# A change to a kernel

A Trainium2 kernel in raw Bass. Each change is traced through the code before it is run; then its result is given, and at the end why.

## The inputs

From the reference program:

~~~python
D_MODEL = 1024
BATCH = 1
SEQ = 128
DEPTH = 2
DEC_BATCH = 1
DEC_SEQ = 256
PAST_LEN = 128
GRID_W = 64
N_HEADS = 8
N_KV_HEADS = 4
HEAD_DIM = 64
KV_GROUP = N_HEADS // N_KV_HEADS
ROPE_THETA = 10000.0
Q_BLOCK = 128
ATTN_Q_W = N_HEADS * HEAD_DIM
ATTN_KV_W = N_KV_HEADS * HEAD_DIM
GMLP_GROUPS = 4
GMLP_CHUNK = 128
GMLP_GROUP_W = 128
GMLP_W = GMLP_GROUPS * GMLP_GROUP_W
DN_HEADS = 4
DN_DK = 128
DN_DV = 128
DN_W = DN_HEADS * DN_DV
DN_CHUNK = 64
CONV_K = 5
N_DIR = 2
N_BRANCH = 3
BRANCH_W = 512
IN_SIZES = (ATTN_Q_W, ATTN_KV_W, ATTN_KV_W, GMLP_W, GMLP_W, 3 * DN_W, N_DIR * DN_HEADS, N_DIR * DN_HEADS, DN_W, N_BRANCH * D_MODEL)
IN_W = sum(IN_SIZES)
FFN_DIM = 2816
N_EXPERTS = 8
TOP_K = 2
EXPERT_DIM = 1408
N_MOD = 6
EPS = 1e-6
kernel_name = 'hybrid_diffusion_prefix_trunk_step'
~~~

The reference program's inputs, by name, type and shape:

~~~text
x_prompt: float32 [1, 128, 1024]
x_sample: float32 [1, 256, 1024]
cache_attn_k: float32 [1, 2, 128, 4, 64]
cache_attn_v: float32 [1, 2, 128, 4, 64]
state_delta: float32 [1, 2, 2, 4, 128, 128]
c: float32 [1, 1024]
c_ctx: float32 [1024]
ada_w: float32 [2, 1024, 6144]
ada_b: float32 [2, 6144]
norms: float32 [2, 4, 1024]
w_in: float32 [2, 1024, 7184]
qk_norm: float32 [2, 2, 64]
gmlp_norm: float32 [2, 512]
gmlp_ws: float32 [2, 4, 128, 128]
gmlp_bs: float32 [2, 4, 128]
dn_conv: float32 [2, 5, 1536]
dn_a_log: float32 [2, 2, 4]
dn_dt_bias: float32 [2, 2, 4]
dn_norm: float32 [2, 128]
w_branch: float32 [2, 3, 512, 1024]
w_out: float32 [2, 1024, 1024]
ffn_w_gate: float32 [1, 1024, 2816]
ffn_w_up: float32 [1, 1024, 2816]
ffn_w_down: float32 [1, 2816, 1024]
moe_router: float32 [1, 1024, 8]
moe_w_gate: float32 [1, 8, 1024, 1408]
moe_w_up: float32 [1, 8, 1024, 1408]
moe_w_down: float32 [1, 8, 1408, 1024]
~~~

## The kernel

This version passes the check below. Parts that the changes do not touch are left out, as marked.

~~~python
import math
from contextlib import ExitStack
import numpy as np
import concourse.bass as bass
from concourse import mybir
F32 = mybir.dt.float32
F32R = mybir.dt.float32r
BF16 = mybir.dt.bfloat16
U32 = mybir.dt.uint32
I32 = mybir.dt.int32
ALU = mybir.AluOpType
ACT = mybir.ActivationFunctionType
AX = mybir.AxisListType
P = 128
D = 1024
KT = D // P
# ... lines 17 to 23 left out
CHUNK = 64
CONV_K = 5
FFN = 2816
NE, ED = 8, 1408
EPS = 1e-6
TOP_K, SLOTS = 2, P
SIDE, REST = 64, 6
VISITS = ((0, None), (1, 0), (None, 1), (2, 2), (None, 3), (3, None))
N_SIDE = 1 + max(s for _, s in VISITS if s is not None)
N_FIX = NE - sum(item is None for item, _ in VISITS)
FIRST = 1 + max(item for item, _ in VISITS if item is not None)
MAX_ITEMS = N_FIX + REST
NI = MAX_ITEMS + 1 + N_SIDE * SIDE // SLOTS
# ... lines 37 to 47 left out
FG, FE = FFN // P, ED // P
C_QA, C_KA, C_U, C_V, C_DN, C_BA, C_Z, C_GATE = 0, 512, 1024, 1536, 2048, 3584, 3600, 4112
NSLOT = 4
SLOT = 4096
# ... lines 52 to 55 left out
T_QKV, T_BA, T_A, T_BT, T_UV, T_G, T_Z = 0, 12, 13, 19, 20, 26, 50
# ... lines 57 to 121 left out
def build(nc, cst_d, x_prompt, x_sample, cache_k, cache_v, state_in, c, c_ctx, ada_w, ada_b, norms, w_in, qk_norm,
# ... lines 123 to 125 left out
    with ctx:
# ... lines 127 to 138 left out
        H = sb_at("hT", KT * TOK)
# ... lines 140 to 146 left out
        rows = sb("rowsT", 64 + 96 + 24 + 120)
        modv = sb("modv", DEPTH * 96)
        sm = sb("small", SMALL)
        def v3(ap, a):
            return ap.rearrange("p (a b) -> p a b", a=a)
# ... lines 152 to 162 left out
        ident, inclL, inclU, same, ones = (cst[:, i * P:(i + 1) * P] for i in range(5))
# ... lines 164 to 205 left out
        CH = slice(0, CHUNK), slice(CHUNK, P)
        def lane_bank(b, x, half=0):
# ... lines 208 to 257 left out
        xslots, yslots = (nc.dram_tensor(n, (NI * SLOTS, D), F32, kind="Internal").ap() for n in ("xslots", "yslots"))
        xg_hi, xg_lo = (v3(gt_split(f"xg_{p}", KT * SLOTS), KT) for p in ("hi", "lo"))
        ehid_hi, ehid_lo = (v3(gt_split(f"ehid_{p}", FE * SLOTS), FE) for p in ("hi", "lo"))
        ehid, esg = gt(512), gt(512)
        ytok, xs = gt(D), gt(D)
        side_y = gt(512)
# ... lines 264 to 266 left out
        before, item = v3(route[:, 2 * P:2 * P + NE * NE], NE), route[:, 2 * P + NE * NE:2 * P + NE * NE + NI]
# ... lines 268 to 284 left out
        side_x, side_ht = v3(H[:, 0:SIDE * KT], KT), v3(H[:, 512:512 + SIDE * FE], FE)
        side_h, side_sg, side_xs = H[:, 1216:1472], H[:, 1472:1728], H[0:SIDE, 1728:1728 + D]
# ... lines 287 to 318 left out
        banks = ctx.enter_context(nc.psum_tensor("bank", [P, 8 * 512], F32))
        B = [banks[:, 512 * i:512 * (i + 1)] for i in range(8)]
# ... lines 321 to 323 left out
        S = {n: sem(n) for n in PER}
        (cst_in, mask_in, rows_in, x_in, bf_ok, rt_mm, rt_ev, side_out, sc_ok, ada_mm, ada_ev, ada_t, ada_cp, mod_ok, lw_in, cache_in, parked,
         unparked, kv_out, st_out, st_in, y_out, gu_g, gu_u, gu_s, gu_f, gu_hi, gu_h, w_hi, w_lo, down_mm, rl_mm, rl_e, ht_mm, ht_ev, route_in,
         ots_full, mw_hi, mv_lo, th_mm, hh_ok, hl_ok, ga_lo, mg_mm, msg_ok, mh_ok, ga_mm, ga_ev, dn_mm, yt_ok,
         route_ok, s_zero, zero_out, rows0, rows1, rows2, xs_in, ys_out, y_a, y_s, xo_ev, sp_turn, act_step, dve_step, pool_step) = (sem(n) for n in (
            "cst_in mask_in rows_in x_in bf_ok rt_mm rt_ev side_out sc_ok ada_mm ada_ev ada_t ada_cp mod_ok lw_in cache_in parked "
            "unparked kv_out st_out st_in y_out gu_g gu_u gu_s gu_f gu_hi gu_h w_hi w_lo down_mm rl_mm rl_e ht_mm ht_ev route_in "
            "ots_full mw_hi mv_lo th_mm hh_ok hl_ok ga_lo mg_mm msg_ok mh_ok ga_mm ga_ev dn_mm yt_ok "
            "route_ok s_zero zero_out rows0 rows1 rows2 xs_in ys_out y_a y_s xo_ev sp_turn act_step dve_step pool_step").split())
        H_BANK = (0, 1, 3, 4, 5, 7)
        moved = (rows0, rows1, rows2)
# ... lines 335 to 342 stand in the diff
            n_item, n_side = VISITS[v + 1] if v + 1 < len(VISITS) else (FIRST, None)
            rows_v = ["rows"] if n_side is not None else []
            hidden_v = [(side_v, b) for b in range(3)] if side_v is not None else []
            turns += hidden_v[0:2] + [("rows", n_side)] * len(rows_v) + hidden_v[2:] if item_v is None else hidden_v + [("rows", n_side)] * len(rows_v)
        def side_bank(s, b):
            alone = [item for item, x in VISITS if x == s][0] is None
            return B[((0, 1, 0) if alone else (4, 5, 4))[b]]
        def side_cols(b, y):
            return 256 if b < M_BLK - 1 or y == 0 else b_width(b) - 256
        def side_pieces(b):
            n = side_cols(b, 1)
            return [(slice(0, P), slice(0, n))] + ([(CH[0], slice(n, 256))] if n < 256 else [])
        def turned(*key):
            return FG + turns.index(key) + 1
        def side_done(s, j):
# ... lines 358 to 363 stand in the diff
            return sum(s is not None for _, s in VISITS[:v])
        def rows_in_by(v):
            n_item, n_side = following(v)
            items = [x for x, _ in VISITS[1:v + 1] + ((n_item, n_side),) if x is not None]
            sides = [x for _, x in VISITS[1:v + 1] + ((n_item, n_side),) if x is not None]
            return 16 * len(items) + 16 * len(sides)
        def visit_of(i):
            return VISITS.index([x for x in VISITS if x[0] == i][0]) if isinstance(i, int) and i < FIRST else i + NE - N_FIX
# ... lines 372 to 393 left out
        M_GU, M_DN, M_SLOT = 6, 4, 5
# ... lines 395 to 455 left out
        def ff_rows(u):
            return range(4 * u, min(4 * u + 4, FG))
# ... lines 458 to 461 left out
        def ff_parts(j):
            u = at_ring("ff", j)
            r0, h0 = slot(u) * SLOT, slot(u + 1) * SLOT
            n, parts = (KT * 256, 2) if j < FF_GU else (len(ff_rows(j - FF_GU)) * D, 1)
            return [(ring[:, r0 + g * n:r0 + (g + 1) * n], ringS[:, h0 + g * n:h0 + (g + 1) * n],
                     ringS[:, r0 + g * n:r0 + (g + 1) * n]) for g in range(parts)]
# ... lines 468 to 470 left out
        for v, (item_v, s) in enumerate(VISITS):
            ahead_v = [(following(v)[1], j) for j in range(2)] if wide_next(v) else []
            if item_v is None:
                slots += [(s, j) for j in range(M_GU + M_DN - 1)] + ahead_v[0:1] + [(s, M_GU + M_DN - 1)] + ahead_v[1:2]
            else:
                slots += ([(s, j) for j in range(2, M_GU + M_DN)] if s is not None else []) + ahead_v
        def m_place(j, split=False):
            if j % M_SLOT == M_SLOT - 1:
# ... lines 479 to 494 stand in the diff
        def m_tiles(j, h):
            k0 = sum(M_PART[j][:h])
            return range(k0, k0 + M_PART[j][h])
# ... lines 498 to 506 left out
        def m_used(eng, j, h, i):
            if j < M_GU:
                eng.wait_ge(mg_mm, G_IT * i + parts_to(j) + h + 1)
            else:
                eng.wait_ge(dn_mm, D_IT * i + parts_to(j, M_GU) + h + 1)
        def m_last(j):
            return len(M_PART[j]) - 1
        def m_upper(act, j, h, i):
            if h == 0:
                act.wait_ge(m_sem(j), m_full(j, visit_of(i)))
            nc.scalar.activation(m_half(w_upper[j % 2], j, h), m_half(m_place(j), j, h), ACT.Copy).then_inc(mw_hi, 1)
        def m_lower(eng, op, j, h, i, done):
            eng.wait_ge(mw_hi, M_IT * i + parts_to(j) + h + 1)
            op.tensor_tensor(m_half(m_place(j, True), j, h), m_half(m_place(j), j, h), m_half(w_upper[j % 2], j, h).bitcast(F32),
                             ALU.subtract).then_inc(done, 1)
        def m_split(pe, j, h, i):
            pe.wait_ge(mv_lo, M_IT * i + parts_to(j) + h + 1)
        def m_dmas(j):
            return 2 if j < M_GU else 1
        def m_sem(j):
            return ots_full if j % M_SLOT == M_SLOT - 1 else s_slot[slot(U_MOE + j % M_SLOT)]
# ... lines 528 to 534 left out
        def _(sp):
            def load(unit, dst, src):
                sp.dma_start(dst, src).then_inc(s_slot[slot(unit)], 16)
# ... lines 538 to 540 left out
            for u, (kind, *at) in enumerate(order):
# ... lines 542 to 562 left out
                elif kind == "w":
# ... lines 564 to 566 left out
                    elif i < 18:
                        n0 = 256 * (i - 14)
                        src = w_branch[layer, :, :, n0:n0 + 256].rearrange("b (k p) n -> p (b k) n", p=P)
                        load(u, wslot(u, 12, 256), src)
                    else:
                        n0 = 512 * (i - 18)
                        load(u, wslot(u, KT, 512), w_out[layer, :, n0:n0 + 512].rearrange("(k p) n -> p k n", p=P))
                elif kind in ("ff_hi", "w_hi"):
                    continue
                elif at[0] < FF_GU:
                    d = ring[:, slot(u) * SLOT:(slot(u) + 1) * SLOT].rearrange("p (g k n) -> p g k n", g=2, k=KT)
                    n0 = 256 * at[0]
                    load(u, d[:, 0], ffn_g[0, :, n0:n0 + 256].rearrange("(k p) n -> p k n", p=P))
                    load(u, d[:, 1], ffn_u[0, :, n0:n0 + 256].rearrange("(k p) n -> p k n", p=P))
# ... lines 581 to 583 left out
            def moe_load(e, j):
                ex = slice(0, 1) if e is None else bass.ds(e, 1)
                g, k, n = m_shape(j)
                r = slice(P * m_first(j), P * (m_first(j) + k))
                d = m_view(m_place(j), j)
                if j < M_GU:
                    n0 = 512 * (j // 2)
                    for g, w in enumerate((moe_g, moe_u)):
# ... lines 592 to 600 stand in the diff
            def store_out(i):
                for half in range(2):
                    sp.wait_ge(yt_ok, 2 * i + half + 1)
                    sp.dma_start(slot_rows(yslots, i)[:, 512 * half:512 * (half + 1)], ytok[:, 512 * half:512 * (half + 1)]).then_inc(ys_out, 16)
            def side_load(s):
                r0 = SIDE0 + SIDE * s
                sp.dma_start(side_xs, xslots[r0:r0 + SIDE, :]).then_inc(xs_in, 16)
            def rows_load(v):
                n_item, n_side = following(v)
# ... lines 610 to 612 left out
                if n_side is not None:
                    if n_side:
                        sp.wait_ge(side_t, turned("rows", n_side - 1))
                    side_load(n_side)
            def used_in(v, j):
                item, s = VISITS[v]
                if item is None:
                    sp.wait_ge(side_mm, side_done(s, j))
# ... lines 621 to 665 left out
            for t in range(NT):
                sp.wait_ge(xo_ev, t + 1)
                dst = y_prompt[0] if t == 0 else y_sample[0, (t - 1) * P:t * P, :]
                sp.dma_start(dst, yrow[0][:, t]).then_inc(y_out, 16)
            sp.wait_ge(y_out, 16 * NT)
        @block.gpsimd
        def _(pool):
# ... lines 673 to 684 left out
            for layer in range(DEPTH):
                wait(pool, "xk", layer, 0)
                for dst, src in ((v3(baw, KT), w_in[layer, :, C_BA:C_BA + 16].rearrange("(k p) n -> p k n", p=P)),
# ... lines 688 to 692 left out
                    pool.dma_start(dst, src).then_inc(lw_in, 16)
# ... lines 694 to 765 left out
            for t in range(NT):
                for j in range(TOP_K):
                    pool.indirect_dma_start(xslots, row_at(t, j), h2tok[:, t], None).then_inc(moved[t], 16)
            n_items = pool.value_load(table[0:1, NI:NI + 1], min_val=N_FIX, max_val=MAX_ITEMS)
# ... lines 770 to 780 stand in the diff
            for t in range(NT):
                for j in range(TOP_K):
                    pool.indirect_dma_start(yrow[j][:, t], None, yslots, row_at(t, j)).then_inc(moved[t], 16)
            pool.wait_ge(unparked, 16 * DEPTH)
# ... lines 785 to 787 left out
        def _(pe):
            mm = nc.tensor.matmul
            def tr(out, in_):
                return nc.tensor.transpose(out, in_, ident)
# ... lines 792 to 884 left out
            for layer in range(DEPTH):
# ... lines 886 to 910 left out
                def row_sums():
# ... lines 912 to 915 left out
                    last.then_inc(S["dst"], 1)
# ... lines 917 to 922 left out
                for j in range(8):
                    if j >= 3:
                        wait(pe, "qkn", layer, j - 1)
                    mm(B[(2, 3, 7)[j % 3]][:, 0:COUT], ident[0:8, j:j + 1].to_broadcast([8, P]), dsq[0:8, 0],
                       start=True, stop=True).then_inc(S["dst"], 1)
# ... lines 928 to 956 left out
                for half in range(2):
                    wait(pe, "kvt_ev", layer, 4 + half)
                    for a in range(2):
                        for n in range(2):
                            src = (kcache if n else qkv[:, 0, 512:768]) if half == 0 else qkv[:, 1 + n, 512:768]
# ... lines 962 to 1155 left out
                for m in range(8):
# ... lines 1157 to 1163 left out
                    raw, low = raw_unit(layer, i), raw_unit(layer, i, True)
# ... lines 1165 to 1236 left out
                if layer == 0:
# ... lines 1238 to 1247 left out
                    for u in range(FF_DN):
# ... lines 1249 to 1253 left out
                        for t in range(NT):
                            if u == 0 and t == NT - 1:
                                pe.wait_ge(gu_h, FG)
# ... lines 1257 to 1267 left out
                else:
# ... lines 1269 to 1306 left out
                    def product(outs, j, h, x_hi, x_lo, n_k):
                        hi, lo = m_view(w_upper[j % 2], j), m_view(m_place(j, True), j)
                        for q in m_tiles(j, h):
                            k = m_first(j) + q
                            for g, out in enumerate(outs):
                                mm(out, x_hi[:, k], hi[:, q, g], start=k == 0, stop=False)
                                mm(out, x_hi[:, k], lo[:, q, g], start=False, stop=False)
                            for g, out in enumerate(outs):
                                last = mm(out, x_lo[:, k], hi[:, q, g], start=False, stop=k == n_k - 1)
                        return last
                    def side_slot(v, j):
                        item, s = VISITS[v]
                        pe.wait_ge(m_sem(j), m_full(j, v))
                        if j == 0:
# ... lines 1321 to 1344 stand in the diff
                        for m in range(2):
                            part = CH[0] if P * m >= side_cols(b, 1) else slice(0, P)
                            n = part.stop
                            last = nc.tensor.transpose(side_bank(s, b)[:, P * m:P * m + n], side_h[part, P * m:P * (m + 1)], ident[part, 0:n])
                        last.then_inc(side_t, 1)
                    def next_rows(v):
                        n_item, n_side = following(v)
                        pe.wait_ge(xs_in, rows_in_by(v))
# ... lines 1353 to 1361 stand in the diff
                        for j in range(M_GU + M_DN):
                            side_slot(v, j)
                            if j in (2, 4):
# ... lines 1365 to 1370 stand in the diff
                    def turn_hidden(b, i):
                        pe.wait_ge(mh_ok, M_BLK * i + b + 1)
                        if b == 2:
                            pe.wait_ge(hl_ok, M_BLK * i + 1)
                        for m in range(b_width(b) // P):
                            last = tr(B[TURN_BANK[b]][:, m * P:(m + 1) * P], ehid[:, m * P:(m + 1) * P])
                        last.then_inc(th_mm, 1)
                    def main_visit(i, v=None, s=None):
                        for j in range(M_GU):
                            b = j // 2
# ... lines 1381 to 1390 stand in the diff
                            if j in (2, 4):
                                turn_hidden(b - 1, i)
                            if s is not None:
                                if j % 2 == 0:
                                    side_turn(s, b)
                                side_slot(v, j + 2)
                        if v is not None:
                            next_rows(v)
                        else:
                            pe.wait_ge(xs_in, rows_in_by(len(VISITS) - 1) + 16 * (i - FIRST + 1))
# ... lines 1401 to 1411 stand in the diff
                                side_slot(v + 1, j - M_GU - 2)
                    for v, (item_v, side_v) in enumerate(VISITS):
                        if item_v is None:
# ... lines 1415 to 1419 left out
                    with pe.Fori(FIRST, n_items) as i:
                        main_visit(i)
                if at["n4"]:
                    ada_units(at["n4"], 2, ada_buf)
                    pe.wait_ge(ada_cp, at["n4"][-1] + 1)
            pe.wait_ge(mod_ok, 4 * DEPTH)
            for q, b in enumerate((0, 1, 6, 7)):
                gain_row(DEPTH - 1, 5, q // 2, q % 2, b)
        @block.scalar
        def _(act):
            go = nc.scalar.activation
            link = linker(act, act_step)
            def copy(out, in_):
                return go(out, in_, ACT.Copy)
            act.wait_ge(rt_ev, 5)
            go(scP[:, :, 0:2], rows[:, 160:176].rearrange("p (s k) -> p k s", s=2), ACT.Silu).then_inc(sc_ok, 1)
# ... lines 1436 to 1444 left out
            def row_copies(layer, idx, qs, bank):
                for q in qs:
                    wait(act, "gr_mm", layer, 4 * idx + q + 1)
                    copy(gain_rows[idx][:, q // 2, 512 * (q % 2):512 * (q % 2 + 1)], B[bank[q]][:, :]).then_inc(S["gr_ev"], 1)
            def h_upper(layer, idx, split=True):
                act.wait_ge(mod_ok, 4 * layer + 2 * idx + 1)
                for k in range(0, KT, 2):
# ... lines 1452 to 1456 left out
                    if split:
                        for i, made in enumerate(("h_a", "h_d")):
                            wait(act, made, layer, 4 * idx + k // 2 + 1)
                            copy(hT_hi[:, k + i], hT[:, k + i]).then_inc(S["h_hi"], 1)
            def upper_w(layer, i, m):
# ... lines 1462 to 1472 left out
                copy(upper_block(layer, i, m), wblock(layer, i, m)).then_inc(S["w_up"], 1)
            def ff_upper(j, it=None, only=slice(0, 2)):
# ... lines 1475 to 1477 left out
                for raw, hi, _ in ff_parts(j)[only]:
                    copy(hi, raw).then_inc(w_hi, 1)
            def ada_copy(n, b, buf):
                act.wait_ge(ada_mm, n + 1)
                copy(ada_rows(n, buf), B[ada_bank(n, b)][:, :]).then_inc(ada_ev, 1)
            for layer in range(DEPTH):
                at = ADA_AT[layer]
                def evac(n, out, func=ACT.Copy, width=512):
                    wait(act, "proj_mm", layer, n + 1)
                    src = B[token_bank(n)] if T_A <= n < T_G or n >= T_Z else feature_bank(n)
                    go(out, src[:, 0:width], func).then_inc(S["proj_ev"], 1)
# ... lines 1489 to 1503 left out
                copy(ba_hi, v3(baw, KT)).then_inc(S["w_up"], 1)
                wait(act, "pads", layer, 1)
                for j in range(12):
                    wait(act, "proj_mm", layer, j + 1)
                    copy(pre[:, j, 2:2 + CTX], feature_bank(j)[:, 0:CTX])
                    copy(pre[:, j, CTX + 6:CTX + 6 + LAT], feature_bank(j)[:, CTX:TOK]).then_inc(S["proj_ev"], 1)
# ... lines 1510 to 1513 left out
                copy(baT, feature_bank(T_BA)[0:16, 0:TOK]).then_inc(S["proj_ev"], 1)
# ... lines 1515 to 1517 left out
                for t in range(NT):
                    wait(act, "proj_mm", layer, T_A + t + 1)
                    for a in range(2):
                        src = B[token_bank(T_A + t)][:, 256 * a:256 * a + 256].rearrange("p (b c d) -> p b c d", b=2, c=2)
                        dst = qkv[:, t, 256 * a:256 * a + 256].rearrange("p (c b d) -> p b c d", b=2, c=2)
# ... lines 1523 to 1533 left out
                wait(act, "dst", layer, 1)
# ... lines 1535 to 1538 left out
                copy(ba, v3(B[0][:, 0:48], NT)).then_inc(S["proj_ev"], 1)
# ... lines 1540 to 1570 left out
                for i in range(6):
                    wait(act, "kvt_mm", layer, i + 1)
                    dst = vtok[:, i] if i < 3 else ktok[:, i - 3]
                    copy(dst, v3(B[2 + i][:, :], 4)).then_inc(S["kvt_ev"], 1)
                for i in range(6):
# ... lines 1576 to 1578 left out
                    elif i < 5:
                        copy(kTt[:, :, 256 * (i - 3):256 * (i - 2)], v3(B[2 + i][:, :], 2)).then_inc(S["tr_ev"], 1)
                    else:
                        copy(wsT, B[7][:, :]).then_inc(S["tr_ev"], 1)
                for t in range(NT):
                    wait(act, "b_t", layer, t + 1)
                    copy(oT[:, 1, :, t * P:(t + 1) * P], v3(B[5 + t][:, :], 4)).then_inc(S["b_ev"], 1)
                n_at = 4 * NT
                for i in range(n_at + 4):
# ... lines 1588 to 1600 left out
                    if 1 <= i <= n_at:
# ... lines 1602 to 1606 left out
                        copy(PTb[:, j % 2, :, 0:w], two(6, w)).then_inc(S["at_pt"], 1)
                    if i >= 7 and i % 4 == 3:
                        t = i // 4 - 1
                        wait(act, "at_ot", layer, t + 1)
                        copy(oT[:, 0, :, t * P:(t + 1) * P], v3(B[t % 2][:, :], 4)).then_inc(S["at_o"], 1)
# ... lines 1612 to 1619 left out
                for pair in range(3):
# ... lines 1621 to 1630 left out
                    for x in range(2):
                        copy(D_MT[x], lane_bank(4, x)).then_inc(S["d_we"], 1)
                    gates_of(pair, "turn")
                    for s in range(1, LAST + 1):
                        wait(act, "d_w", layer, 5 * pair + s)
                        for x in range(2):
                            copy(D_W[x], lane_bank(2, x)).then_inc(S["d_we"], 1)
# ... lines 1638 to 1640 left out
                    for half in range(2):
                        copy(D_KWs[:, :, :, CH[half]], kw_bank(half)).then_inc(S["d_uwe"], 1)
# ... lines 1643 to 1652 left out
                for t in range(NT):
                    wait(act, "oc_mm", layer, 3)
                    copy(oT[:, 2, :, t * P:(t + 1) * P], v3(B[2 + t][:, :], 4)).then_inc(S["oc_ev"], 1)
# ... lines 1656 to 1659 left out
                def split_unit(i):
# ... lines 1661 to 1663 left out
                    copy(wb_hi[(i - 15) % 2], raw_unit(layer, i)).then_inc(S["o_up"], 1)
                def split_out(name):
# ... lines 1666 to 1668 left out
                    copy(wo_upper(name), raw_unit(layer, i)[:, k0:k1]).then_inc(S["o_up"], 1)
                def split_merged(m):
                    wait(act, "br_ev", layer, m + 1)
                    copy(merged_hi[:, m], merged[:, m]).then_inc(S["o_up"], 1)
                sigmoids(0)
                wait(act, "oc_ev", layer, 3)
                for b in range(3):
                    copy(o_hi[:, 4 * b:4 * b + 4], oT[:, b]).then_inc(S["o_up"], 1)
# ... lines 1677 to 1738 left out
                else:
                    h_upper(layer, 1, False)
                    act.wait_ge(ht_mm, 2 * NT)
                    for n in range(2 * NT):
                        copy(h2tok[:, n // 2, 512 * (n % 2):512 * (n % 2 + 1)], B[H_BANK[n]][:, :]).then_inc(ht_ev, 1)
# ... lines 1744 to 1746 left out
                    def gathered(i):
                        for half in range(2):
                            act.wait_ge(ga_mm, 2 * i + half + 1)
                            copy(xg_hi[:, 4 * half:4 * half + 4], v3(B[4 + half][:, :], 4)).then_inc(ga_ev, 1)
                    def hidden_upper(b, i):
                        act.wait_ge(th_mm, M_BLK * i + b + 1)
                        n = b_width(b) // P
                        copy(ehid_hi[:, 4 * b:4 * b + n], v3(B[TURN_BANK[b]][:, 0:n * P], n)).then_inc(hh_ok, 1)
                    def gate_silu(b, i):
                        act.wait_ge(mg_mm, G_IT * i + parts_to(2 * b + 2))
                        n = b_width(b)
                        go(esg[:, 0:n], B[GU_BANK[b][0]][:, 0:n], ACT.Silu).then_inc(msg_ok, 1)
                    def ahead(j, h, i):
                        j2, i2 = (j + 2, i) if j + 2 < M_GU + M_DN else (j + 2 - M_GU - M_DN, i + 1)
# ... lines 1761 to 1771 stand in the diff
                            last = go(side_sg[ps, cs], side_bank(s, b)[ps, cs], ACT.Silu)
                        last.then_inc(side_s, 1)
                    def side_copy(s, b):
                        act.wait_ge(side_t, turned(s, b))
                        out, turned_b = side_ht[:, 4 * b:], v3(side_bank(s, b)[:, 0:2 * P], 2)
                        for y in range(2):
# ... lines 1778 to 1788 stand in the diff
                        side_silu(s, 0)
                        side_copy(s, 0)
                        side_silu(s, 1)
                        side_copy(s, 1)
# ... lines 1793 to 1805 stand in the diff
                        for b in range(M_BLK):
                            ahead(2 * b, 0, i)
                            ahead(2 * b, 1, i)
                            if b:
# ... lines 1810 to 1812 left out
                            if b < M_BLK - 1:
                                ahead(2 * b + 1, 0, i)
                                gate_silu(b, i)
                                ahead(2 * b + 1, 1, i)
                                if s is not None:
                                    side_silu(s, b + 1)
                        gate_silu(M_BLK - 1, i)
# ... lines 1820 to 1846 stand in the diff
                    gathered(0)
                    for v, (item_v, side_v) in enumerate(VISITS):
                        if item_v is None:
                            side_visit(v)
                        else:
                            item_upper(item_v, following(v)[0] is None, v, side_v)
                    act.wait_ge(route_ok, 5)
                    last_item = act.value_load(table[0:1, NI + 1:NI + 2], min_val=N_FIX - 1, max_val=MAX_ITEMS - 1)
                    with act.Fori(FIRST, last_item) as i:
                        item_upper(i, False)
                    item_upper(last_item, True)
                    break
            link(go(vss, vss, ACT.Sqrt, bias=eps1, scale=0.0))
            for q, b in enumerate((0, 1, 6, 7)):
                wait(act, "gr_mm", DEPTH - 1, 4 + q + 1)
                copy(grow[:, q // 2, 512 * (q % 2):512 * (q % 2 + 1)], B[b][:, :]).then_inc(S["gr_ev"], 1)
            def scaled(t):
                act.wait_ge(moved[t], 64)
                go(yrow[0][:, t], yrow[0][:, t], ACT.Copy, scale=m8[:, 8 * t:8 * t + 1]).then_inc(y_a, 1)
            def sum_root(t):
                act.wait_ge(y_s, t + 1)
# ... lines 1868 to 1876 left out
        def _(dve):
# ... lines 1878 to 1888 left out
            for i, (lo, n) in enumerate(((0, 64), (64, 96), (160, 24), (184, 120))):
                dve.wait_ge(rt_mm, 4)
                v.tensor_copy(rows[:, lo:lo + n], B[0][:, i * P:i * P + n]).then_inc(rt_ev, 1)
# ... lines 1892 to 1894 left out
            def ada_take(n, b):
                layer, i = divmod(n, ADA_U)
                dve.wait_ge(ada_t, n + 1)
                dst = mod[:, layer].rearrange("p a k s -> p (a k) s")[:, 4 * i:4 * i + 4]
                v.tensor_tensor(dst, v3(B[ada_bank(n, b)][:, 0:8], 4), bc(adab[:, layer, 4 * i:4 * i + 4], 2), ALU.add).then_inc(ada_cp, 1)
# ... lines 1900 to 1911 left out
            def x_diag(layer, idx, t):
                wait(dve, "x_rt", layer, NT * idx + t + 1)
                link(v.reciprocal(xss[:, t:t + 1], xss[:, t:t + 1]))
                v.tensor_scalar(diag[:, t], ident, xss[:, t:t + 1], None, ALU.mult).then_inc(S["x_dg"], 1)
# ... lines 1916 to 1932 left out
            for layer in range(DEPTH):
# ... lines 1934 to 1969 left out
                for j in range(8):
                    wait(dve, "dst", layer, j + 2)
# ... lines 1972 to 2135 left out
                def low_part(name, out, raw, high):
                    wait(dve, "o_up", layer, O_UP.index(name) + 1)
                    v.tensor_tensor(out, raw, high.bitcast(F32), ALU.subtract).then_inc(S["o_lo"], 1)
# ... lines 2139 to 2184 left out
                def lower_parts(j, it=None, only=slice(0, 2)):
                    for g, (raw, hi, lo) in list(enumerate(ff_parts(j)))[only]:
                        dve.wait_ge(w_hi, ff_part(j, it, g))
                        v.tensor_tensor(lo, raw, hi.bitcast(F32), ALU.subtract).then_inc(w_lo, 1)
# ... lines 2189 to 2233 left out
                else:
# ... lines 2235 to 2321 left out
                    def side_gate(s, b):
                        dve.wait_ge(side_s, FG + M_BLK * s + b + 1)
# ... lines 2324 to 2327 left out
                    def side_visit(v_):
                        s = VISITS[v_][1]
                        i, n_side = following(v_)
# ... lines 2331 to 2335 left out
                    def hidden_lower(b, i):
                        dve.wait_ge(hh_ok, M_BLK * i + b + 1)
                        n = b_width(b) // P
                        ks = slice(4 * b, 4 * b + n)
                        v.tensor_tensor(ehid_lo[:, ks], v3(B[TURN_BANK[b]][:, 0:n * P], n), ehid_hi[:, ks].bitcast(F32),
                                        ALU.subtract).then_inc(hl_ok, 1)
                    def hidden_gate(b, i):
                        n = b_width(b)
                        dve.wait_ge(msg_ok, M_BLK * i + b + 1)
                        v.tensor_tensor(ehid[:, 0:n], B[GU_BANK[b][1]][:, 0:n], esg[:, 0:n], ALU.mult).then_inc(mh_ok, 1)
                    def half_lower(j, h, i, s=None):
                        if s is not None and h == 0:
                            dve.wait_ge(side_mm, side_done(s, j))
# ... lines 2349 to 2429 left out
~~~

## The check

Each version is built for the chip and then run in the instruction-level simulator with its race detector on. The run must end, and the outputs must be finite and agree with the reference within bounds. A version can fail by a data race, a semaphore race, a deadlock, NaN or inf, wrong values, a read of memory that it has not written, or a refusal by the build. The simulator fills memory that was never written with NaN and refuses most reads of bytes that still belong to an earlier tile.

## Change 1, to the kernel above

~~~diff
--- before.py
+++ after.py
@@ -335,8 +335,8 @@
         Y_BANK, T_BANK, ROW_BANK = (4, 6, 0), (2, 3, 4, 5), (6, 7, 4, 5)
         def y_of(t):
             return banks[:, 512 * Y_BANK[t]:512 * Y_BANK[t] + D]
-        GU_BANK, TURN_BANK, OUT_BANK = ((0, 1), (6, 7), (0, 1)), (2, 3, 2), (3, 2)
-        SIDE_ROWS, SIDE_DOWN = 6, (7, 6)
+        GU_BANK, TURN_BANK, OUT_BANK = ((0, 1), (6, 7), (0, 1)), (2, 3, 2), (3, 6)
+        SIDE_DOWN = 7
         side_mm, side_s, side_g, side_t, side_u, side_yt = gu_g, gu_s, gu_f, gu_u, gu_h, gu_hi
         turns = []
         for v, (item_v, side_v) in enumerate(VISITS):
@@ -358,6 +358,10 @@
             return FG + slots.index((s, j)) + 1
         def following(v):
             return VISITS[v + 1] if v + 1 < len(VISITS) else (FIRST, None)
+        def rows_bank(v):
+            return B[6 if VISITS[v][0] is None else 0]
+        def items_before(v):
+            return sum(item is not None for item, _ in VISITS[:v])
         def wide_next(v):
             return None not in following(v)
         def sides_before(v):
@@ -479,16 +483,16 @@
                 return (otS if split else OT)[:, 0:SLOT]
             k = slot(U_MOE + j % M_SLOT)
             return (ringS if split else ring)[:, k * SLOT:(k + 1) * SLOT]
-        M_PART = ((1, 1, 2), (2, 2), (2, 2), (2, 2), (2, 2), (2, 2), (3, 3), (3, 2), (3, 3), (3, 2))
+        M_PART = ((1, 1, 2), (2, 2), (2, 2), (2, 2), (2, 2), (2, 2), (2, 1), (2, 1), (2, 1), (1, 1))
         def parts_of(j):
             return range(len(M_PART[j]))
         def parts_to(j, first=0):
             return sum(len(M_PART[x]) for x in range(first, j))
         G_IT, D_IT, M_IT = parts_to(M_GU), parts_to(M_GU + M_DN, M_GU), parts_to(M_GU + M_DN)
         def m_shape(j):
-            return (2, 4, 512 if j < M_GU - 2 else 384) if j < M_GU else (1, 6 - j % 2, 512)
+            return (2, 4, 512 if j < M_GU - 2 else 384) if j < M_GU else (2, min(3, FE - 3 * (j - M_GU)), 512)
         def m_first(j):
-            return 4 * (j % 2) if j < M_GU else 6 * (j % 2)
+            return 4 * (j % 2) if j < M_GU else 3 * (j - M_GU)
         M_BLK = M_GU // 2
         def b_width(b):
             return m_shape(2 * b)[2]
@@ -592,9 +596,8 @@
                         src = w[0, ex, r, n0:n0 + n].rearrange("a (k p) n -> p (a k) n", p=P)
                         sp.dma_start(d[:, :, g], src).then_inc(m_sem(j), 16)
                 else:
-                    n0 = 512 * ((j - M_GU) // 2)
-                    src = moe_d[0, ex, r, n0:n0 + n].rearrange("a (k p) n -> p (a k) n", p=P)
-                    sp.dma_start(d[:, :, 0], src).then_inc(m_sem(j), 16)
+                    src = moe_d[0, ex, r, :].rearrange("a (k p) n -> p (a k) n", p=P)
+                    sp.dma_start(d.rearrange("p k g n -> p k (g n)"), src).then_inc(m_sem(j), 16)
             def slot_rows(x, i):
                 one = slice(i, i + 1) if isinstance(i, int) else bass.ds(i, 1)
                 return x.rearrange("(i p) n -> i p n", p=P)[one].rearrange("a p n -> p (a n)")
@@ -770,11 +773,10 @@
             for done in moved:
                 pool.wait_ge(done, 32)
             for s in range(N_SIDE):
-                pool.wait_ge(side_yt, FG + 2 * s + 2)
+                pool.wait_ge(side_yt, FG + s + 1)
                 r0 = SIDE0 + SIDE * s
-                dst = yslots[r0:r0 + SIDE, :].rearrange("p (h x n) -> x p h n", h=2, x=2)
                 for x in range(2):
-                    pool.dma_start(dst[x], v3(side_y[CH[x]], 2)).then_inc(side_out, 16)
+                    pool.dma_start(yslots[r0:r0 + SIDE, 512 * x:512 * (x + 1)], side_y[CH[x]]).then_inc(side_out, 16)
             pool.wait_ge(side_out, 32 * N_SIDE)
             pool.wait_ge(ys_out, 32 * n_items + 1)
             link(nc.gpsimd.tensor_tensor(place2, place2, place2, ALU.subtract))
@@ -1321,24 +1323,20 @@
                             pe.wait_ge(side_u, turned("rows", s))
                             if item is not None:
                                 pe.wait_ge(ga_lo, 2 * item + 2)
-                        if j in (4, 6):
-                            pe.wait_ge(side_u, turned(s, j // 2 - 2))
-                        if j == 7:
-                            pe.wait_ge(side_u, turned(s, 2))
-                        if j == 8 and s + 1 < N_SIDE:
-                            pe.wait_ge(side_u, turned("rows", s + 1))
+                        if j in (4, 6, 7, 8):
+                            pe.wait_ge(side_u, turned(s, max(0, j - 6)))
                         if j == 6 and s:
-                            pe.wait_ge(side_yt, FG + 2 * s)
+                            pe.wait_ge(side_yt, FG + s)
                         raw = m_view(m_place(j), j)
                         g, n_q, n = m_shape(j)
-                        half = (j - M_GU) // 2
-                        out = v3(side_bank(s, j // 2)[:, :], 2) if j < M_GU else v3(B[SIDE_DOWN[half]][:, 0:256], 1)
+                        out = v3(side_bank(s, j // 2) if j < M_GU else B[SIDE_DOWN], 2)
                         x, n_k = (side_x, KT) if j < M_GU else (side_ht, FE)
                         for q in range(n_q):
                             kt = m_first(j) + q
                             for y in range(2):
                                 w = side_cols(j // 2, y) if j < M_GU else 256
-                                last = mm(out[CH[y], :, 0:w], x[:, kt], raw[:, q, :, 256 * y:256 * y + w], start=kt == 0, stop=kt == n_k - 1)
+                                part = raw[:, q, :, 256 * y:256 * y + w] if j < M_GU else v3(raw[:, q, y], 2)
+                                last = mm(out[CH[y], :, 0:w], x[:, kt], part, start=kt == 0, stop=kt == n_k - 1)
                         last.then_inc(side_mm, 1)
                     def side_turn(s, b):
                         pe.wait_ge(side_g, FG + M_BLK * s + b + 1)
@@ -1353,9 +1351,12 @@
                         if n_item is not None:
                             for half in range(2):
                                 turn_rows(half)
-                        if n_side is not None:
+                    def next_side_rows(v):
+                        if following(v)[1] is not None:
+                            if VISITS[v][0] is None:
+                                pe.wait_ge(yt_ok, 2 * items_before(v))
                             for m in range(KT):
-                                last = nc.tensor.transpose(B[SIDE_ROWS][:, SIDE * m:SIDE * (m + 1)], side_xs[:, P * m:P * (m + 1)], ident[CH[0], CH[0]])
+                                last = nc.tensor.transpose(rows_bank(v)[:, SIDE * m:SIDE * (m + 1)], side_xs[:, P * m:P * (m + 1)], ident[CH[0], CH[0]])
                             last.then_inc(side_t, 1)
                     def side_visit(v):
                         s = VISITS[v][1]
@@ -1365,6 +1366,7 @@
                                 side_turn(s, j // 2 - 1)
                             if j == M_GU - 1:
                                 next_rows(v)
+                                next_side_rows(v)
                                 side_turn(s, M_BLK - 1)
                             if j >= M_GU + 2 and wide_next(v):
                                 side_slot(v + 1, j - M_GU - 2)
@@ -1381,10 +1383,12 @@
                             outs = [B[x][:, 0:b_width(b)] for x in GU_BANK[b]]
                             if j < 2:
                                 pe.wait_ge(ga_lo, 2 * i + j + 1)
+                            if j == 2 and (v is None or v):
+                                pe.wait_ge(yt_ok, 2 * i)
                             if j == 2 and v is None:
-                                pe.wait_ge(side_yt, FG + 2 * N_SIDE)
+                                pe.wait_ge(side_yt, FG + N_SIDE)
                             elif j == 2 and sides_before(v):
-                                pe.wait_ge(side_yt, FG + 2 * sides_before(v))
+                                pe.wait_ge(side_yt, FG + sides_before(v))
                             for h in parts_of(j):
                                 m_split(pe, j, h, i)
                                 product(outs, j, h, xg_hi, xg_lo, KT).then_inc(mg_mm, 1)
@@ -1401,11 +1405,13 @@
                             for half in range(2):
                                 turn_rows(half)
                         turn_hidden(M_BLK - 1, i)
+                        if v is not None:
+                            next_side_rows(v)
                         for j in range(M_GU, M_GU + M_DN):
-                            pe.wait_ge(hl_ok, M_BLK * i + (2 if j == M_GU else M_BLK))
+                            pe.wait_ge(hl_ok, M_BLK * i + min(j - M_GU + 1 if j > M_GU else 2, M_BLK))
                             for h in parts_of(j):
                                 m_split(pe, j, h, i)
-                                product([B[OUT_BANK[(j - M_GU) // 2]][:, :]], j, h, ehid_hi, ehid_lo, FE).then_inc(dn_mm, 1)
+                                product([B[x][:, :] for x in OUT_BANK], j, h, ehid_hi, ehid_lo, FE).then_inc(dn_mm, 1)
                             if s is not None and j < M_GU + 2:
                                 side_slot(v, j + 2)
                             elif v is not None and j >= M_GU + 2 and wide_next(v):
@@ -1761,11 +1767,11 @@
                         m_used(act, j, next((x for x in parts_of(j) if m_end(j2, h) <= m_end(j, x)), m_last(j)), i)
                         m_upper(act, j2, h, i2)
                     def out_half(half, i):
-                        act.wait_ge(dn_mm, D_IT * i + parts_to(M_GU + 2 * half + 2, M_GU))
+                        act.wait_ge(dn_mm, D_IT * i + D_IT)
                         copy(ytok[:, 512 * half:512 * (half + 1)], B[OUT_BANK[half]][:, :]).then_inc(yt_ok, 1)
-                    def side_rows(s):
+                    def side_rows(v, s):
                         act.wait_ge(side_t, turned("rows", s))
-                        copy(side_x, v3(B[SIDE_ROWS][:, :], KT)).then_inc(side_u, 1)
+                        copy(side_x, v3(rows_bank(v)[:, :], KT)).then_inc(side_u, 1)
                     def side_silu(s, b):
                         act.wait_ge(side_mm, side_done(s, 2 * b + 1))
                         for ps, cs in side_pieces(b):
@@ -1778,11 +1784,11 @@
                             n = side_cols(b, y) // P
                             last = copy(out[:, 2 * y:2 * y + n], turned_b[:, 0:n, SIDE * y:SIDE * (y + 1)])
                         last.then_inc(side_u, 1)
-                    def side_half(s, half):
-                        act.wait_ge(side_mm, side_done(s, M_GU + 2 * half + 1))
-                        if s and half == 0:
+                    def side_outs(s):
+                        act.wait_ge(side_mm, side_done(s, M_GU + M_DN - 1))
+                        if s:
                             act.wait_ge(side_out, 32 * s)
-                        copy(side_y[:, 256 * half:256 * (half + 1)], B[SIDE_DOWN[half]][:, 0:256]).then_inc(side_yt, 1)
+                        copy(side_y, B[SIDE_DOWN][:, :]).then_inc(side_yt, 1)
                     def side_visit(v):
                         s = VISITS[v][1]
                         i, n_side = following(v)
@@ -1793,13 +1799,14 @@
                         side_silu(s, 2)
                         gathered(i)
                         if n_side is not None:
-                            side_rows(n_side)
+                            side_rows(v, n_side)
                         side_copy(s, 2)
                         act.wait_ge(dn_mm, D_IT * i)
-                        for half in range(2):
-                            side_half(s, half)
-                            for h in parts_of(half):
-                                m_upper(act, half, h, i)
+                        for h in parts_of(0):
+                            m_upper(act, 0, h, i)
+                        side_outs(s)
+                        for h in parts_of(1):
+                            m_upper(act, 1, h, i)
                     def item_upper(i, last, v=None, s=None):
                         if s is not None:
                             side_silu(s, 0)
@@ -1820,27 +1827,23 @@
                         ahead(M_GU - 1, 0, i)
                         hidden_upper(M_BLK - 1, i)
                         ahead(M_GU - 1, 1, i)
-                        if s is not None:
-                            side_half(s, 0)
                         n_item, n_side = following(v) if v is not None else (i + 1, None)
                         if n_item is not None:
                             gathered(n_item)
                         if n_side is not None:
-                            side_rows(n_side)
+                            side_rows(v, n_side)
                         for j in range(M_GU, M_GU + 2):
                             for h in parts_of(j + 2):
                                 ahead(j, h, i)
                         if s is not None:
-                            side_half(s, 1)
+                            side_outs(s)
                         act.wait_ge(ys_out, 32 * i + 1)
-                        out_half(0, i)
                         if not last:
-                            for h in parts_of(0):
-                                ahead(M_GU + 2, h, i)
-                        out_half(1, i)
-                        if not last:
-                            for h in parts_of(1):
-                                ahead(M_GU + 3, h, i)
+                            for j in (M_GU + 2, M_GU + 3):
+                                for h in parts_of(j + 2 - M_GU - M_DN):
+                                    ahead(j, h, i)
+                        for half in range(2):
+                            out_half(half, i)
                     for j in range(2):
                         for h in parts_of(j):
                             m_upper(act, j, h, 0)
~~~

### Trace

**1. The diff, hunk by hunk.**
- Bank tables: `OUT_BANK` goes (3,2) → (3,6); `SIDE_ROWS` (B6) goes; `SIDE_DOWN` (7,6) → 7.
- `rows_bank(v)`: B6 in a side visit, B0 otherwise. `items_before` is new.
- `M_PART`, `m_shape`, `m_first`: down units hold 3, 3, 3, 2 k-tiles by 1024 columns.
- `moe_load`: one DMA of full rows per down unit.
- Pool: `side_yt` counts one per side; each half row is stored from its partitions of `side_y`.
- PE `side_slot`: new `side_u` waits, `side_yt` FG+s, output into B7.
- PE rows: `next_side_rows` splits from `next_rows`, with a `yt_ok` wait in side visits.
- PE `main_visit`: `yt_ok` wait at j=2, new `hl_ok` thresholds, two output banks per down unit.
- ACT: `out_half` waits for the whole down product; `side_outs` replaces `side_half`; both output copies move after the next item's first two units.

**2. Unit shapes.** FE = 11, so j=6..9 give min(3, 11−3(j−6)) = 3, 3, 3, 2, first tiles 0, 3, 6, 9, and parts (2,1),(2,1),(2,1),(1,1). The sums are 3, 3, 3, 2. A unit is 3·2·512 = 3072 elements, inside SLOT 4096. Each down unit keeps two parts, so `D_IT` stays 8. `d.rearrange("p k g n -> p k (g n)")` places columns 0..511 at g=0 and 512..1023 at g=1, which `hi[:, q, g]` reads. `m_view`, `m_half` and `m_end` are left out.

**3. Do the hidden-block waits cover the new k ranges?** `min(j - M_GU + 1 if j > M_GU else 2, M_BLK)` gives 2, 2, 3, 3. Unit 6 reads k 0..2 and unit 7 reads 3..5 (blocks 0 and 1); unit 8 reads 6..8, reaching block 2, and waits for 3. The side waits give `turned(s, 0)`, `(s,0)`, `(s,1)`, `(s,2)` for j=4, 6, 7, 8, which match k 0..2, 3..5 and 6..8. These thresholds are sufficient.

**4. Side output layout.** `out[CH[y], :, 0:w]` with `v3(raw[:, q, y], 2)` is [64, 2, 256] on both sides. Partitions 0–63 of B7 receive columns 0..511, and 64–127 receive 512..1023. The pool stores `side_y[CH[x]]` to columns 512x onward, so positions agree. `side_outs(s)` waits `side_out` 32·s, which is two DMAs of 16 per earlier side. The next side waits `side_yt` FG+s before B7 is rewritten. In visit 1, unit 6 writes B7 after `turn_hidden(1, i)` waited for `mh_ok`, so the DVE gate read of B7 has ended.

**5. Rows banks.** Visit 0 puts rows 0 into B0 after `turn_hidden(2)`, which waited for the gate of block 2. Visit 0 then runs `side_slot(1, 0)` ahead, with its `side_u` wait on rows 0, before visit 1 rewrites B0. Visit 1 puts rows 1 in B0; visit 2's unit 0 waits for them. Visit 2 uses B6 after `yt_ok` 2·`items_before(2)` = 4, both output halves of items 0 and 1. Rows 2 are waited for in the ahead `side_slot(3, 0)`, before visit 3 writes B6. Visit 3 repeats the B0 case; visits 4 and 5 have no side rows. The `turns` order still matches: hidden 0, 1, rows, hidden 2 in a side visit, and three hidden then rows in a main visit.

**6. Can the later output copies hang?** ACT now finishes `ahead(8, …)` and `ahead(9, …)` before `out_half`. Those wait on down products of item i and on loads of units 0 and 1 of item i+1. PE item i+1 waits `yt_ok` 2(i+1) only at j=2, and the two copies need nothing from PE after item i. `side_outs` waits for side unit 9, which PE issues after j=7 with no dependence on that copy. One dependence remains, whether SP issues both loads before `store_out(i)`; those SP lines are left out. No cycle is shown.

**7. B3 and B6 between items.** B6 is the gate bank of block 1 (`GU_BANK[1]` = (6,7)) and also the second output bank. Item i's first write to B6 is at j=2, behind `pe.wait_ge(yt_ok, 2 * i)`. Item 0 has no predecessor and skips it. `turn_hidden(1)` writes B3 at j=4, after the same wait. Within an item, the gate's B6 read ends before `mh_ok` of block 1, waited for at j=4, and B3's last reader is behind `hl_ok` 2. Item-to-item reuse is ordered.

**8. Who writes B6 after the last item?** The per-item wait protects item i−1 only, so the last output needs a wait after the loop. PE's printed lines after `with pe.Fori(FIRST, n_items) as i: main_visit(i)` are:
`if at["n4"]:` with `ada_units(...)` and `pe.wait_ge(ada_cp, at["n4"][-1] + 1)`, then `pe.wait_ge(mod_ok, 4 * DEPTH)`, then `for q, b in enumerate((0, 1, 6, 7)): gain_row(DEPTH - 1, 5, q // 2, q % 2, b)`.
At q=2 PE writes B6. On ACT, `item_upper(last_item, True)` ends with `out_half(0)` reading B3 and `out_half(1)` reading `B[OUT_BANK[1]]`, now B6. The increment after that read is `yt_ok` 2·`n_items`, and no printed PE line waits for that value.

**9. Could another edge order it?** `mod_ok` concerns modulation values; no printed line derives it from an output copy. ACT leaves the layer loop by `break` and then waits for `gr_mm`, so ACT waits on PE here and not the reverse. The `mh_ok` waits release B0, B1, B6 and B7 only from the gate reads. That sufficed with outputs in B3 and B2, which the closing loop never touches. The body of `gain_row` is left out, but it is a helper with layer and bank arguments, and the call carries no item count for `yt_ok`.

**10. Timing and hazard.** ACT waits for all of `dn_mm` and `ys_out`, then copies B3 before B6. PE needs only the short B0 and B1 products before B6, so overlap or overwrite is likely. The Trainium skill's page on PSUM says the hardware does not arbitrate a TensorE write against a ScalarE read in the same bank and quadrant: it is a collision with wrong data. Even without overlap, the accesses have no semaphore between them.

**11. Weighing.** Layout, counts and reuse within the visits hold. The unordered pair is PE's closing `gain_row` write of B6 against ACT's last `out_half(1)` read. It arises on every run's dependency graph, whatever the item count. The hidden SP order is a lesser, unshown risk. The forecast is a data race reported on bank 6 near the end of the kernel.

Verdict before the run: it fails with a data race (chance of passing: 10 in 100).

### Result

The version failed with a data race.

~~~text
PsumBankConflict: PSUM bank conflict (core 0): Activation READ(bank) and the earlier PE WRITE(bank) both use PSUM bank 6, partitions 0-31, and nothing orders them: the earlier instruction is PE instruction #10442 and engine Activation is only synchronized with PE instructions through #10432.
Prior Instruction I-12393 :  PE Matmult out=[dt.float32@bank_set+3200:[[4096, 128], [1, 128]]] in=[dt.float32@cst_set:[[1006, 128], [1, 128]], dt.float32@modv_set+179:[[192, 128], [0, 128]]] start_tensor_calc=True stop_tensor_calc=True tile_size=(128, 128) tile_position=(0, 0) 
Current Instruction I-14500 : ACT Activation wait:S[dn_mm]>=R[Activation_tmp_14495] out=[dt.float32@gates_set+6400:[[9216, 128], [1, 512]]] in=[dt.float32@bank_set+3072:[[4096, 128], [1, 512]], 0, 1, 0] func=ActivationFunctionType.Copy  update:S[yt_ok]++1
~~~

## Trying a fix

Steps 8 and 9 found this fault. I-12393 is the closing `gain_row` write (offset 3200, in bank 6); I-14500 is ACT's last `out_half(1)` read (offset 3072), whose `yt_ok` increment PE must await at 2·`n_items`.

~~~diff
--- before.py
+++ after.py
@@ -1426,4 +1426,5 @@
                     with pe.Fori(FIRST, n_items) as i:
                         main_visit(i)
+                    pe.wait_ge(yt_ok, 2 * n_items)
                 if at["n4"]:
                     ada_units(at["n4"], 2, ada_buf)
~~~

Every item adds two to `yt_ok`, so the wait holds PE until the last B3 and B6 reads end, before any closing write. ACT needs only earlier `dn_mm` counts and `ys_out` stores for these copies, so no cycle shows. `n_items` is already PE's loop bound. The remaining risk is a left-out use of `yt_ok`, or a later fault in the output gather or the values; steps 2 to 7 make both look small. Chance of passing: 88 in 100.

The patched version passed the check.

The patched version passed, so the wait on `yt_ok` at 2·`n_items` brings neither a deadlock nor a second fault in the check; it was not run on a chip. It cures the fault and keeps the whole change. It also holds the closing writes of B0 and B1, which need no such wait; what is given up is their overlap with the last copies. The same wait inside the closing `gain_row` loop, before the write at q=2, should keep it; that placement was not run.

## Why change 1 failed

The rule is that a write to a PSUM bank and quadrant must be ordered after the last read of that bank and quadrant by another engine, for instance by a wait on a semaphore that counts that read or by a chain of waits that follows from it. The wait for 2·i at j=2 of item i counts the copies of earlier items only. Before the change the outputs were in B3 and B2, which the closing loop does not touch.

A run on a chip could go wrong too. The Trainium skill's PSUM page states that a TensorE write and a ScalarE read at the same time in one bank and quadrant are not arbitrated: the hardware raises an error, and the read mostly gets wrong data. If PE merely came first, the output would be overwritten.

The trace in hindsight. The forecast was right, by the right cause. Steps 8 and 9 decided it, and both hold. The result settles step 9's doubt about the left-out `gain_row` body: it supplied no ordering. Step 4 misstates one shape: the output is [64, 2, 256], but the operand `v3(raw[:, q, y], 2)` has 128 partitions, the contraction dimension; only the free shape, 2 by 256, agrees. Step 6's doubt about SP's load order rested on left-out lines; the patched version keeps that order and ends, so no hang follows from it there. Step 10's "overlap or overwrite is likely" was a timing guess; the message shows missing order, not overlap on a chip.

To carry over. When a change moves a result to another PSUM bank, check the bank's next writer after the loop as well as inside it: a wait within each item for the previous item's copies does not cover those of the last item.
